# A change to a kernel

A Trainium2 kernel in raw Bass. Each change is traced through the code before it is run; then its result is given, and at the end why.

## The inputs

From the reference program:

~~~python
D_MODEL = 1024
BATCH = 1
SEQ = 256
DEPTH = 1
GRID_W = 64
CTX_LEN = 256
HEAD_DIM = 64
N_Q_HEADS = 8
N_KV_HEADS = 2
Q_PER_KV = N_Q_HEADS // N_KV_HEADS
ATTN_WIDTH = N_Q_HEADS * HEAD_DIM
KV_WIDTH = N_KV_HEADS * HEAD_DIM
WINDOW = 128
BLOCK = 128
ROPE_BASE = 10000.0
ROPE_PAIRS = HEAD_DIM // 4
CONV_WIDTH = D_MODEL // 2
CONV_K = 3
PEER_HEADS = 8
PEER_KEY_DIM = 256
PEER_N_KEYS = 128
PEER_N_EXPERTS = PEER_N_KEYS * PEER_N_KEYS
PEER_TOPK = 16
PEER_CHUNK = 128
N_MOD = 6
EPS = 1e-6
NEG_INF = -1e30
PROJ_SIZES = (ATTN_WIDTH, KV_WIDTH, KV_WIDTH, CONV_WIDTH, CONV_WIDTH, CONV_WIDTH, D_MODEL, D_MODEL)
PROJ_WIDTH = sum(PROJ_SIZES)
PROJ_SPLITS = tuple(int(s) for s in np.cumsum(PROJ_SIZES)[:-1])
KV_START = ATTN_WIDTH
KV_END = ATTN_WIDTH + 2 * KV_WIDTH
DEPTH_2 = 2
N_HEADS = 16
N_KV_HEADS_2 = 4
ROT_DIM = HEAD_DIM // 4
ROPE_THETA = 500000.0
MOBA_BLOCK = 256
MOBA_TOPK = 3
MOBA_QCHUNK = 32
D_FF = 2816
CONV_W = 3
N_A = DEPTH_2 // 2
N_B = DEPTH_2 - N_A
def setup_inputs(seed=0):
    out = dict(first_inputs(seed))
    for name, value in second_inputs(seed + 1).items():
        if name != "x":
            out[name + "_2"] = value
    return out
def setup_inputs(seed=0):
    import zlib
    import numpy as np
    out = dict(_drawn_inputs(seed))
    spreads = {}
    factors = {'attn_sink': 8.0,
     'attn_norm_2': 8.0,
     'kv_norm_2': 8.0,
     'sinks_b_2': 61.225,
     'ffn_norm_2': 4.712,
     'conv_b_2': 8.0,
     'final_norm_2': 8.316}
    for name, (base, spread) in spreads.items():
        noise = np.random.default_rng([zlib.crc32(name.encode()), seed]).standard_normal(out[name].shape)
        drawn = base * np.exp(spread * noise) if base else spread * noise
        out[name] = jnp.asarray(drawn.astype(out[name].dtype))
    for name, factor in factors.items():
        out[name] = (out[name] * factor).astype(out[name].dtype)
    return out
~~~

## The kernel

This version passes the check below. Parts that the changes do not touch are left out, as marked.

~~~python
from contextlib import ExitStack
import numpy as np
import concourse.bass as bass
from concourse import mybir
F32 = mybir.dt.float32
F32R = mybir.dt.float32r
U32 = mybir.dt.uint32
I32 = mybir.dt.int32
ALU = mybir.AluOpType
ACT = mybir.ActivationFunctionType
AX = mybir.AxisListType
P = 128
# ... lines 13 to 16 left out
HD = 64
# ... lines 18 to 23 left out
W_IN_CHUNKS = [2, 0, 1] + list(range(3, 17))
# ... lines 25 to 83 left out
def shape_constants():
    c = np.zeros((P, C_END), np.float32)
    c[:, C_IDENT:C_IDENT + P] = np.eye(P)
    for m in range(P):
        d, base = m % HD, m - m % HD
        quarter, half = HD // 4, HD // 2
        first = (d % half) < quarter
# ... lines 91 to 100 left out
        where = (t // 64 if d < half else t % 64).astype(np.float32)
# ... lines 102 to 118 left out
        self.before = 0
# ... lines 120 to 133 left out
def build(nc, a, out):
    ctx = ExitStack()
    with ctx:
# ... lines 137 to 157 left out
        (wlow,) = over(("wlow", [P, SLOTS, CHUNK], F32R))
        wring = sb("wring", [P, SLOTS, CHUNK])
# ... lines 160 to 203 left out
        banks = ctx.enter_context(nc.psum_tensor("banks", [P, 8, 512], F32))
# ... lines 205 to 248 left out
        scaled, h_ready = sem("scaled"), sem("h_ready")
        kv_made, kv_read = sem("kv_made"), sem("kv_read")
        proj_made, proj_read = sem("proj_made"), sem("proj_read")
        rot_made, roped = sem("rot_made"), sem("roped")
        dup_made, dup_read = sem("dup_made"), sem("dup_read")
        w_rounded, w_split = sem("w_rounded"), sem("w_split")
# ... lines 255 to 294 left out
        def attention_plan(which):
            heads, each = ((HEADS_1, 2), (HEADS_2, 4), (HEADS_2, 4))[which]
            plan = dict(groups=[], which=which)
            for half in range(heads // 8):
                for qb in range(TB):
                    for first in range(8 * half, 8 * half + 8, each):
                        blocks = 4 if which == 0 else qb + 1
                        heads_in = list(range(first, first + each, 2)) + list(range(first + 1, first + each, 2))
                        g = dict(n=group_count[0], first=first, heads=heads_in, qb=qb, blocks=blocks,
                                 half=half, last=first + each == 8 * half + 8)
# ... lines 305 to 307 left out
                        g["sink0"] = (8 * half, None, 8 + 8 * half)[which]
                        plan["groups"].append(g)
# ... lines 310 to 312 left out
                plan.update(q=q2, k=lambda h: k2[:, h // 2, :], v=v2, vcol=lambda h: h * HD, o=o2)
            else:
                plan.update(q=q2, k=lambda h: kdup2[:, h // 4, :], v=v2, vcol=lambda h: (h // 4) * HD, o=o2)
            groups = plan["groups"]
            for i in range(len(groups) + 4):
                if 1 <= i <= len(groups):
                    g = groups[i - 1]
                    g["quads"] = []
                    for _ in range(len(g["heads"]) * g["blocks"] // 4):
                        g["quads"].append((quad_count[0], quad_count[1]))
                        quad_count[0] += 1
                        quad_count[1] += 1
                if 3 <= i < len(groups) + 3 and groups[i - 3]["last"]:
                    g = groups[i - 3]
                    g["finish"], g["finish_quad"] = finish_count[0], quad_count[0]
                    finish_count[0] += 1
                    quad_count[0] += 1
            plan["quads_end"] = quad_count[0]
            return plan
        plans = [attention_plan(n) for n in range(3)]
        every_group = [g for plan in plans for g in plan["groups"]]
        for g in every_group:
            done = [f["finish"] for f in every_group if f["last"] and f["n"] < g["n"] and f["bank"] == g["bank"]]
            g["finish_before"] = done[-1] if done else None
        finish_quads = [g["finish_quad"] for g in every_group if g["last"]]
        def sinks_before(g):
            return sum(f["last"] and f["sink0"] is not None for f in every_group[:g["n"]])
        def exps_before(g):
            return sum(len(f["heads"]) for f in every_group[:g["n"]])
        def norm_bank(norm):
            return banks[:, (4, 5, 4, 6, 5, 6, 6, 6)[norm], 0:T]
        def normed(norm, tiles=KT):
            return norm * KT // 2 + (tiles + 1) // 2
        proj2 = [[("q", n) for n in range(4)] + [("k", n) for n in range(4)] + [("v", n) for n in range(4)],
                 [("k", 0)] + [("q", n) for n in range(4)] + [("v", 0)]]
        def chunk_of(w, n):
            return w[n * P:(n + 1) * P, :]
        chunks = []
        fills = [0] * SLOTS
        splits = 0
        def add(src, used, kts=KT, split=True):
            nonlocal splits
            slot = len_of_ring[0] % SLOTS
            len_of_ring[0] += 1
            c = dict(src=src, used=used, slot=slot, kts=kts, landed=16 * (fills[slot] + 1))
            fills[slot] += 1
            if split:
                c["split"] = splits
                splits += 1
            chunks.append(c)
            return c
        len_of_ring = [0]
        mod_chunks, in_chunks = [], []
        def add_mods(first, last):
            for p in range(first, last):
                mod_chunks.append(add(chunk_of(a["w_mod"], MODS_PE[p]), (mod_rows, p + 1), split=False))
        def mod_bank(p):
# ... lines 370 to 377 stand in the diff
        mix_chunks = [add(chunk_of(a["w_mix_out"], i), (mix_made, 9 + i)) for i in range(4)]
        pq_chunks = [add(chunk_of(a["peer_w_q"], i), (pq_made, i + 1), split=False) for i in range(8)]
        add_mods(ROWS_2, ROWS_3)
        proj2_chunks, wo_chunks, ffn_plan = [], [], []
        for l in range(LAYERS):
            if l == 0:
                srcs = [chunk_of(a["w_qkv_a_2"], i) for i in range(12)]
            else:
                srcs = ([chunk_of(a["w_kv_b_2"], 0)] + [chunk_of(a["w_q_b_2"], i) for i in range(4)] +
                        [chunk_of(a["w_kv_b_2"], 1)])
            done = sum(len(c) for c in proj2_chunks)
            proj2_chunks.append([add(src, (proj2_made, done + i + 1)) for i, src in enumerate(srcs)])
            wo_chunks.append([add(chunk_of((a["w_o_a_2"], a["w_o_b_2"])[l], i), (wo_made, 4 * l + i + 1))
                              for i in range(4)])
            first = splits
            up0 = l * 2 * FF_STEPS
            gate = add(chunk_of(a["w_up_2"], up0), (gate_made, l * FF_STEPS + 1))
            value = add(chunk_of(a["w_up_2"], up0 + FF_STEPS), (value_made, l * FF_STEPS + 1))
            slots = [gate["slot"], value["slot"], len_of_ring[0] % SLOTS]
            ffn_plan.append(dict(slots=slots, fills=[fills[slots[0]] - 1, fills[slots[1]] - 1, fills[slots[2]]],
                                 split=first))
            len_of_ring[0] += 2
            fills[slots[0]] += FF_STEPS
            fills[slots[1]] += FF_STEPS - 1
            fills[slots[2]] += FF_STEPS - 1
            splits += 3 * FF_STEPS - 2
        to_split = [c for c in chunks if "split" in c]
        def half_views(slot, kts, tensor):
            v = tensor[:, slot, :].rearrange("p (k n) -> p k n", k=kts)
            if kts == 2:
                return [v[:, j, :] for j in range(2)]
            n = CHUNK // kts // 2
            return [v[:, :, j * n:(j + 1) * n] for j in range(2)]
        def ffn_split(l, kind, i, last=False):
            base = 2 * ffn_plan[l]["split"]
            if kind == "down":
                return base + 4 + 6 * i + (0 if last else 4)
            return base + (0 if kind == "gate" else 2) + (6 * i - 2 if not isinstance(i, int) or i > 0 else 0)
        block = ctx.enter_context(nc.Block())
        @block.sync
        def _(sp):
            held = [None] * SLOTS
            def load(slot, src, used):
                if held[slot] is not None:
                    sp.wait_ge(*held[slot])
                sp.dma_start(wring[:, slot, :], src).then_inc(landed[slot], 16)
                held[slot] = used
            def load_mod(i):
                sp.dma_start(mod_early[i].rearrange("p k n -> p (k n)"), chunk_of(a["w_mod"], i)).then_inc(mod_in[i], 16)
            for i in range(3):
                load_mod(i)
            sp.dma_start(xT[:, :, :].rearrange("p k t -> p (k t)"), a["x"]).then_inc(x_in, 16)
            for i in range(3, MODS_EARLY):
                load_mod(i)
            sp.dma_start(cT[:, :, :].rearrange("p k t -> p (k t)"), a["ctx"]).then_inc(ctx_in, 16)
            at = 0
            while at < SLOTS:
# ... lines 435 to 437 left out
            for l in range(LAYERS + 1):
                while at < len(chunks):
                    c = chunks[at]
                    if c is in_chunks[5]:
                        sp.wait_ge(h_ready, normed(1))
# ... lines 443 to 474 left out
        def _(pe):
            high_low = ((a_high, a_low), (c_high, c_low), (f_high, f_low))
            def passes(dst, w, x, k, first, last, w_moves=False):
                (wh, wl), (xh, xl) = w, x
                for n, (l, r) in enumerate(((wh, xh), (wh, xl), (wl, xh))):
                    if w_moves:
                        l, r = r, l
                    mm = nc.tensor.matmul(dst, l(k), r(k), start=first and n == 0, stop=last and n == 2)
                return mm
            def tile_pair(bank, c, operand, coming=None, only=(0, 1), columns=0):
                for j in only:
                    if columns % 2 == 0:
                        half = j if c["kts"] == KT else columns // 2
                        if j == 0 or c["kts"] == KT:
                            pe.wait_ge(w_split, 2 * c["split"] + half + 1)
                    at = (columns + j) * P
                    wh, wl = (t[:, c["slot"], :].rearrange("p (k n) -> p k n", k=c["kts"])[:, :, at:at + P]
                              for t in (whigh, wlow))
                    for k in range(c["kts"]):
                        if coming is not None and j == only[0] and k % 2 == 0:
                            pe.wait_ge(coming[0], coming[1] + k // 2 + 1)
                        mm = passes(banks[:, bank, j * T:(j + 1) * T],
                                    (lambda k: wh[:, k, :], lambda k: wl[:, k, :]),
                                    (lambda k: operand[0][:, k, :], lambda k: operand[1][:, k, :]),
                                    k, k == 0, k == c["kts"] - 1)
                return mm
# ... lines 501 to 509 left out
            def token_major(dst, c, operand, tb, lo, width):
                for k in range(KT):
                    mm = passes(dst, tuple((lambda k, t=t: t[:, c["slot"], :].rearrange("p (k n) -> p k n", k=KT)
# ... lines 513 to 521 left out
                    if k % 2 == 0:
                        pe.wait_ge(norm_squares, (norms * KT + k) // 2 + 1)
                    mm = nc.tensor.matmul(norm_bank(norms), averaging, src[:, k, :], start=(k == 0),
                                          stop=(k == KT - 1))
                mm.then_inc(norm_sums, 1)
                norms += 1
            def scale_columns(which):
                pe.wait_ge(scale_ready, which + 1)
                for b in range(TB):
                    mm = nc.tensor.matmul(banks[:, 7, b:b + 1], rstd[0:1, 0, b * P:(b + 1) * P], ones[0:1, 0:1],
                                          start=True, stop=True)
                mm.then_inc(rcol_made, 1)
            def mod_turn(p):
                pe.wait_ge(mod_row_read, p + 1)
                for j in range(2):
                    t = 2 * MODS_PE[p] + j
                    mm = nc.tensor.transpose(banks[:, 7, 2 * t:2 * t + 2], mod_row[:, p % 2, j * P:(j + 1) * P],
                                             ident[0:2, 0:2])
                mm.then_inc(mod_made, 1)
            def mod_chunk(p):
                started = p not in (0, ROWS_1, ROWS_2)
                if started and mod_bank(p) == mod_bank(p - 1):
                    mod_turn(p - 1)
                if p < ROWS_1:
                    pe.wait_ge(mod_in[MODS_PE[p]], 16)
                    w = mod_early[MODS_PE[p]]
                else:
                    c = mod_chunks[p - ROWS_1]
                    pe.wait_ge(landed[c["slot"]], c["landed"])
                    w = wring[:, c["slot"], :].rearrange("p (k n) -> p k n", k=KT)
                for k in range(KT):
                    mm = nc.tensor.matmul(banks[0:2, mod_bank(p), WIDE:2 * WIDE], csil[:, k, :], w[:, k, :],
                                          start=(k == 0), stop=(k == KT - 1))
                mm.then_inc(mod_rows, 1)
                if started and mod_bank(p) != mod_bank(p - 1):
                    mod_turn(p - 1)
                if p + 1 in (ROWS_1, ROWS_2, ROWS_3):
                    mod_turn(p)
            def mod_columns(n):
                pe.wait_ge(mod_added, n + 1)
                for j in range(2):
                    t = 2 * MODS_DVE[n] + j
                    for which in range(2):
                        mm = nc.tensor.matmul(banks[:, 7, 2 * t + which:2 * t + which + 1],
                                              mod_sum[:, n, which, j * P:(j + 1) * P], ones[:, 0:1], start=True,
                                              stop=True)
                mm.then_inc(mod_columns_made, 1)
            pe.wait_ge(cond_ready, 1)
            for p in range(ROWS_1):
                mod_chunk(p)
                if p == 1:
                    norm_sum()
                if p == 3:
                    mod_columns(0)
            mod_columns(1)
            pe.wait_ge(norm_squares, KT)
            norm_sum(ctx_squares)
            def key_value(j, half):
# ... lines 580 to 586 stand in the diff
                    mm = passes(banks[:, 3 + 3 * half, j * T:(j + 1) * T], (lambda k: wh[:, k, :], lambda k: wl[:, k, :]),
                                (lambda k: high_low[j][0][:, k, :], lambda k: high_low[j][1][:, k, :]), k, k == 0,
# ... lines 589 to 603 stand in the diff
                    nc.tensor.matmul(banks[:, 3, 0:T], const[:, C_ROT1:C_ROT1 + P], kraw[:, 0:T], start=True,
                                     stop=True).then_inc(rot_made, 1)
                    pe.wait_ge(proj_read, 2)
                    for g in range(2):
                        nc.tensor.matmul(banks[:, 5 + g, :], const[:, C_ROT1:C_ROT1 + P],
                                         q1[:, 2 * g:2 * g + 2, :].rearrange("p k t -> p (k t)"), start=True,
                                         stop=True).then_inc(rot_made, 1)
                if i == 6:
                    pe.wait_ge(roped, 1)
                    for g in range(2):
                        nc.tensor.matmul(banks[:, 3 + g, :], const[:, C_DUP + g * P:C_DUP + (g + 1) * P], kraw,
                                         start=True, stop=True).then_inc(dup_made, 1)
                if i == 8:
                    pe.wait_ge(roped, 2)
                    for b4 in range(4):
                        mm = nc.tensor.transpose(banks[:, 5, b4 * P:(b4 + 1) * P], kv_turned[:, b4 * P:(b4 + 1) * P], ident)
                    mm.then_inc(kv_made, 1)
            def attention(which):
                plan = plans[which]
                groups = plan["groups"]
                def score(g):
                    pair = g["n"] % 2
                    if g["n"] >= 2:
                        pe.wait_ge(score_read, g["n"] - 1)
                    width = g["blocks"] * P
                    each = len(g["heads"]) // 2
                    for j, h in enumerate(g["heads"]):
                        base = (h % 2) * HD
                        at = (j % each) * width
                        mm = nc.tensor.matmul(banks[:, 2 * pair + j // each, at:at + width],
                                              plan["q"][base:base + HD, h // 2, g["qb"] * P:(g["qb"] + 1) * P],
                                              plan["k"](h)[base:base + HD, 0:width], start=True, stop=True)
                    mm.then_inc(score_made, 1)
                def bank_of(quad):
                    if quad >= 2:
                        pe.wait_ge(quad_copied, quad - 1)
                    return 4 + quad % 2
                def turn(g):
                    for n, (quad, _e) in enumerate(g["quads"]):
                        bank = bank_of(quad)
                        for b in range(4):
                            at = 4 * n + b
                            if at % g["blocks"] == 0:
                                pe.wait_ge(exp_ready, exps_before(g) + at // g["blocks"] + 1)
                            mm = nc.tensor.transpose(banks[:, bank, b * P:(b + 1) * P],
                                                     scores[:, g["n"] % 2, at * P:(at + 1) * P], ident)
                        mm.then_inc(quad_turned, 1)
                def weigh(g):
                    blocks = g["blocks"]
                    if g["first"] % 8 == 0 and g["finish_before"] is not None:
                        pe.wait_ge(o_scaled, g["finish_before"] + 1)
                    for n, (quad, e) in enumerate(g["quads"]):
                        pe.wait_ge(quad_copied, quad + 1)
                        for b in range(4):
                            at = 4 * n + b
                            h = g["heads"][at // blocks]
                            kb = at % blocks
# ... lines 661 to 672 left out
                def wo_part(g, half):
                    if half == 0 and g < 3:
                        pe.wait_ge(score_read, groups[len(groups) - 2 + g // 2]["n"] + 1)
                    c = wo_chunks[which - 1][g]
                    for j in range(2):
                        pe.wait_ge(w_split, 2 * c["split"] + j + 1)
                        for k in range(4 * half, 4 * half + 4):
                            for n, (w, x) in enumerate(((whigh, a_high), (whigh, a_low), (wlow, a_high))):
                                mm = nc.tensor.matmul(
                                    banks[:, g, j * T:(j + 1) * T],
                                    w[:, c["slot"], :].rearrange("p (k n) -> p k n", k=KT)[:, k, j * P:(j + 1) * P],
                                    x[:, k, :], start=(half == 0 and j == 0 and k == 0 and n == 0),
# ... lines 685 to 707 left out
            pe.wait_ge(proj_read, 16)
# ... lines 709 to 713 left out
            for n, c in enumerate(out_chunks):
# ... lines 715 to 718 left out
                for j in range(2):
                    if g >= 4:
                        pe.wait_ge(mix_read, g - 3)
                    mm = tile_pair(g % 4, c, high_low[n // 2], columns=2 * j)
# ... lines 723 to 725 left out
            for i, c in enumerate(mix_chunks):
                mm = tile_pair(g % 4, c, high_low[0], (merge_ready, 0) if i == 0 else None)
# ... lines 728 to 731 left out
            def key_scores(h):
# ... lines 733 to 735 left out
                for b in range(TB):
                    for half in range(2):
                        at = (2 * b + half) * P
                        mm = nc.tensor.matmul(banks[:, 4 + h % 2, at:at + P],
                                              peer_q[:, h % 2, half, b * P:(b + 1) * P], keysT[:, 2 * h + half, :],
# ... lines 741 to 776 left out
            for n in range(ROWS):
                b, k = divmod(n, CHOSEN)
                pe.wait_ge(diag_ready, n + 1)
                for half in range(2):
                    mm = nc.tensor.matmul(banks[:, 2 + 2 * b + half, :], diag[:, n % DIAGS, :],
                                          ring[n % RING][:, D + half * 512:D + (half + 1) * 512],
# ... lines 783 to 798 left out
            for l in range(LAYERS):
# ... lines 800 to 811 left out
                for (kind, c), chunk in zip(proj2[l], proj2_chunks[l]):
# ... lines 813 to 817 left out
                    operand = high_low[2 if l == 1 and kind != "q" else 0]
                    if m >= 3:
                        pe.wait_ge(proj2_read, m - 2)
                    if kind == "v":
                        pe.wait_ge(w_split, 2 * chunk["split"] + 2)
# ... lines 823 to 826 left out
                    else:
                        mm = tile_pair(m % 3, chunk, operand, (h_ready, normed(norm, 0)) if norm else None)
# ... lines 829 to 834 left out
                    if kind != "v":
                        pending.append(m)
# ... lines 837 to 850 left out
                def ffn_up(i, first=False):
                    for s, made, taken in ((0, gate_made, gate_taken), (1, value_made, value_taken)):
                        if not (first and l == 0):
                            pe.wait_ge(taken, i + f0)
                        for j in range(2):
                            pe.wait_ge(w_split, ffn_split(l, ("gate", "value")[s], i) + (j + 1))
                            wh, wl = (t[:, slots[s], :].rearrange("p (k n) -> p k n", k=KT)[:, :, j * P:(j + 1) * P]
                                      for t in (whigh, wlow))
                            for k in range(KT):
                                if first and s == 0 and j == 0 and k % 2 == 0:
                                    pe.wait_ge(h_ready, normed((3, 6)[l], k + 2))
# ... lines 862 to 868 left out
                def ffn_down(i, first=False, last=False):
                    pe.wait_ge(ff_ready, i + (f0 + 1))
                    for kk in range(2):
                        pe.wait_ge(w_split, ffn_split(l, "down", i, last) + (kk + 1))
# ... lines 873 to 875 left out
                        for t in range(KT):
                            for n, (w, g) in enumerate(((wh, gh), (wh, gl), (wl, gh))):
# ... lines 878 to 906 left out
        def _(act):
# ... lines 908 to 912 left out
            def copy(dst, src):
                return nc.scalar.activation(dst, src, ACT.Copy)
            def flat(v):
                return v.rearrange("p k t -> p (k t)")
            def round_weights(slot, kts, landed_value):
# ... lines 918 to 920 left out
                for src, dst in zip(half_views(slot, kts, wring), half_views(slot, kts, whigh)):
                    copy(dst, src).then_inc(w_rounded, 1)
# ... lines 923 to 928 left out
            def square(src, ready, count, step=1, dst=hT):
# ... lines 930 to 932 left out
                for g in range(4):
                    act.wait_ge(ready, count + (g + 1) * step)
                    nc.scalar.activation(dst[:, 2 * g:2 * g + 2, :], src[:, 2 * g:2 * g + 2, :],
                                         ACT.Square).then_inc(norm_squares, 1)
                norms += 1
            def sqrt(norm):
                act.wait_ge(norm_sums, norm + 1)
                nc.scalar.activation(root[:, norm % 2, :], norm_bank(norm), ACT.Sqrt,
                                     bias=const[:, C_EPS:C_EPS + 1]).then_inc(norm_root, 1)
            def square_x(norm):
                square(xT, x_part, 0)
                sqrt(norm)
            def round_gained(part, gain, high):
                for g in range(4):
                    act.wait_ge(x_part, part + g + 1)
                    for k in (2 * g, 2 * g + 1):
                        ins = nc.scalar.activation(high[:, k, :], xT[:, k, :], ACT.Copy, scale=gain[:, k:k + 1])
                    ins.then_inc(h_rounded, 1)
            def columns_out(which):
                act.wait_ge(rcol_made, which + 1)
                copy(rcol, banks[:, 7, 0:TB]).then_inc(rcol_read, 1)
            def rows_out(i):
                act.wait_ge(mod_rows, i + 1)
                if i >= 2:
                    act.wait_ge(mod_made, i - 1)
                copy(mod_row[:, i % 2, :], banks[0:2, mod_bank(i), WIDE:2 * WIDE]).then_inc(mod_row_read, 1)
            act.wait_ge(vec_in, 16)
            nc.scalar.activation(csil[:, :, :].rearrange("p k s -> p s k"),
                                 vcol[:, V_C:V_C + 16].rearrange("p (s k) -> p s k", s=2), ACT.Silu).then_inc(cond_ready, 1)
            for p in range(ROWS_1):
                if p == 1:
                    square(xT, x_in, 16, step=0)
                if p == 2:
                    act.wait_ge(ident_in, 16)
                    sqrt(0)
                if p == 5:
                    act.wait_ge(mod_rows, 1)
                    square(cT, ctx_in, 16, step=0, dst=ctx_squares)
                rows_out(p)
            round_next()
            def shift(dst, count, group, which, high=None):
                for k in range(KT):
                    act.wait_ge(scaled, count + k + 1)
                    ins = nc.scalar.activation(dst[:, k, :], dst[:, k, :], ACT.Identity,
                                               bias=mod[:, group * KT + k, which:which + 1])
                    ins.then_inc(shifted_x if high is not None else shifted, 1)
                    if high is not None and k % 2:
                        act.wait_ge(shifted_x, count + k + 1)
                        copy(high[:, k - 1:k + 1, :], dst[:, k - 1:k + 1, :]).then_inc(h_rounded, 1)
            def round_norm(count, src, high):
                for g in range(4):
                    act.wait_ge(scaled, count + 2 * g + 2)
                    copy(high[:, 2 * g:2 * g + 2, :], src[:, 2 * g:2 * g + 2, :]).then_inc(h_rounded, 1)
            shift(hT, 0, 0, 0, a_high)
            round_next()
            sqrt(1)
            shift(cT, KT, 0, 1, c_high)
            round_next()
            dests = [(q1, 0, ACT.Copy), (q1, 1, ACT.Copy)]
            for d in (gb, gc, gu):
                dests += [(d, 0, ACT.Copy), (d, 1, ACT.Copy)]
            for d in (sg_a, sg_c):
                dests += [(d, j, ACT.Sigmoid) for j in range(4)]
            for i, (dst, j, func) in enumerate(dests):
                if i == 1:
                    act.wait_ge(kv_made, 1)
                    copy(kraw, banks[:, 3, :]).then_inc(kv_read, 1)
                    act.wait_ge(kv_made, 2)
                    copy(kv_turned, banks[:, 6, :]).then_inc(kv_read, 1)
                act.wait_ge(proj_made, i + 1)
                nc.scalar.activation(flat(dst[:, 2 * j:2 * j + 2, :]), banks[:, i % 3, :], func).then_inc(proj_read, 1)
                if i == 7:
                    for g in range(2):
                        act.wait_ge(dup_made, g + 1)
                        copy(kdup1[:, g, :], banks[:, 3 + g, :]).then_inc(dup_read, 1)
                if i == 9:
                    act.wait_ge(kv_made, 3)
                    copy(v1.rearrange("p b n -> p (b n)"), banks[:, 5, :]).then_inc(kv_read, 1)
                    act.wait_ge(angles_ready, 1)
                    nc.scalar.activation(sin2[:, :], tmp[:, 0, 0:T], ACT.Sin)
                    nc.scalar.activation(cos2[:, :], tmp[:, 0, T:2 * T], ACT.Sin).then_inc(tables_ready, 1)
                if i < 14:
                    round_next()
                if i == 10:
                    act.wait_ge(z_made, 1)
                    copy(flat(c_high[:, 0:4, :]), flat(zconv[:, :, :])).then_inc(z_rounded, 1)
            def attention(which):
                plan = plans[which]
                groups = plan["groups"]
                def exps(g):
                    width = g["blocks"] * P
                    act.wait_ge(max_ready, g["n"] + 1)
                    for j, h in enumerate(g["heads"]):
                        part = scores[:, g["n"] % 2, j * width:(j + 1) * width]
                        nc.scalar.activation(part, part, ACT.Exp, bias=lowered[:, g["half"], g["qb"], h % 8:h % 8 + 1],
                                             accum_out=expsum[:, g["half"], g["qb"], h % 8:h % 8 + 1]
                                             ).then_inc(exp_ready, 1)
                    if g["last"] and g["sink0"] is not None:
                        act.wait_ge(sink_shifted, sinks_before(g) + 1)
                        nc.scalar.activation(sinkexp[:, g["half"], g["qb"], :], sinkexp[:, g["half"], g["qb"], :],
                                             ACT.Exp).then_inc(sink_ready, 1)
                def copies(g):
                    for quad, e in g["quads"]:
                        act.wait_ge(quad_turned, quad + 1)
                        if e >= 4:
                            act.wait_ge(pv_made, e - 3)
                        copy(probsT[:, e % 4, :], banks[:, 4 + quad % 2, :]).then_inc(quad_copied, 1)
                def heads_out(g):
                    act.wait_ge(quad_turned, g["finish_quad"] + 1)
                    part = (slice(None), slice(4 * g["half"], 4 * g["half"] + 4), slice(g["qb"] * P, (g["qb"] + 1) * P))
                    copy(plan["o"][part], banks[:, 4 + g["finish_quad"] % 2, :].rearrange("p (t q) -> p t q", t=4)
                         ).then_inc(quad_copied, 1)
                    act.wait_ge(quad_copied, g["finish_quad"] + 1)
                    copy(a_high[part], plan["o"][part]).then_inc(o_rounded, 1)
                for i in range(len(groups) + 4):
                    if i < len(groups):
                        exps(groups[i])
                    if 1 <= i <= len(groups):
                        copies(groups[i - 1])
                    if which == 0:
                        rows_out(ROWS_1 + i)
                    if which > 0 and i == 1:
                        round_next()
                    if 3 <= i < len(groups) + 3 and groups[i - 3]["last"]:
                        heads_out(groups[i - 3])
            attention(0)
            for _ in range(3):
                round_next()
            for g in range(4):
                if g < 2:
                    round_next()
# ... lines 1064 to 1107 left out
            def acc_out(b):
                act.wait_ge(row_used, (b + 1) * CHOSEN)
                for half in range(2):
                    copy(peer_acc[:, b, half * 512:(half + 1) * 512], banks[:, 2 + 2 * b + half, :]
# ... lines 1112 to 1131 left out
            for l in range(LAYERS):
# ... lines 1133 to 1155 left out
                for n, (kind, c) in enumerate(proj2[l]):
# ... lines 1157 to 1174 left out
                if l == 1:
                    act.wait_ge(dup2_made, 4)
                    copy(flat(kdup2[:, :, :]), banks[:, 6:8, :].rearrange("p b n -> p (b n)")).then_inc(dup2_read, 1)
# ... lines 1178 to 1241 left out
        def _(dve):
            step = Steps(dve, dve_step)
            def flat(v):
                return v.rearrange("p k t -> p (k t)")
            V = nc.vector
            def angles():
# ... lines 1248 to 1254 left out
                step.link(V.tensor_scalar(turns, turns, 12582912.0, None, ALU.add))
                step.link(V.tensor_scalar(turns, turns, -12582912.0, None, ALU.add))
                for part in (6.28125, 1.9340515136718750e-3, 1.2556659146e-6):
                    step.link(V.scalar_tensor_tensor(out=ang, in0=turns, scalar=-part, in1=ang, op0=ALU.mult, op1=ALU.add))
# ... lines 1259 to 1261 left out
                V.tensor_scalar(tmp[:, 0, T:2 * T], turns, -1.0, float(np.pi / 2), ALU.mult, ALU.add).then_inc(angles_ready, 1)
            split_next = iter(to_split)
            def low_weights(slot, kts, count):
                for j, (w, high, low) in enumerate(zip(*(half_views(slot, kts, t) for t in (wring, whigh, wlow)))):
                    dve.wait_ge(w_rounded, count + (j + 1))
                    V.tensor_tensor(low, w, high.bitcast(F32), ALU.subtract).then_inc(w_split, 1)
            def low_next():
                c = next(split_next, None)
                if c is not None:
                    low_weights(c["slot"], c["kts"], 2 * c["split"])
            def low_pair(dst, src, high):
                return V.tensor_tensor(dst, src, high.bitcast(F32), ALU.subtract)
# ... lines 1274 to 1276 left out
            def scale(dst, src, i, gain, ready, pairs=None, norm=None):
                def low(g):
                    dve.wait_ge(h_rounded, normed(norm, 2 * g + 2))
                    sl = slice(2 * g, 2 * g + 2)
                    low_pair(pairs[1][:, sl, :], dst[:, sl, :], pairs[0][:, sl, :]).then_inc(h_ready, 1)
                for k in range(KT):
                    V.scalar_tensor_tensor(out=dst[:, k, :], in0=src[:, k, :], scalar=gain[:, k:k + 1],
# ... lines 1284 to 1288 left out
            def low_gained(norm, gain, high, low):
                for g in range(4):
# ... lines 1291 to 1294 left out
                    ins.then_inc(h_ready, 1)
            def modulation(first, last):
                bias = vcol[:, V_BMOD + first:V_BMOD + last].unsqueeze(2).to_broadcast([P, last - first, 2])
                return V.tensor_tensor(mod[:, first:last, :],
                                       banks[:, 7, 2 * first:2 * last].rearrange("p (t s) -> p t s", s=2), bias, ALU.add)
            def gains(n, group, which, norm):
                return V.scalar_tensor_tensor(out=gain1[:, n, :], in0=mod[:, group * KT:(group + 1) * KT, which],
                                              scalar=1.0, in1=vcol[:, norm:norm + KT], op0=ALU.add, op1=ALU.mult)
            def mod_by_rows(n):
                w = mod_early[MODS_DVE[n]]
                dve.wait_ge(mod_in[MODS_DVE[n]], 16)
                for k in range(KT):
                    step.settle()
                    for which in range(2):
# ... lines 1309 to 1311 left out
                        else:
                            ins = V.scalar_tensor_tensor(out=total, in0=w[:, k, :], scalar=csil[:, k, which:which + 1],
                                                         in1=total, op0=ALU.mult, op1=ALU.add)
# ... lines 1315 to 1346 left out
            V.tensor_tensor(kraw[:, 0:T], kraw[:, 0:T], tmp[:, 0, 0:T], ALU.add).then_inc(roped, 1)
            for g in range(2):
# ... lines 1349 to 1355 left out
                V.tensor_tensor(pair, pair, t, ALU.add).then_inc(roped, 1)
# ... lines 1357 to 1362 left out
            dve.wait_ge(proj_read, 8)
            step.link(V.tensor_tensor(flat(gu[:, :, :]), flat(gu[:, :, :]), flat(gc[:, :, :]), ALU.mult))
# ... lines 1365 to 1370 left out
            for k in range(CONV_TILES):
                step.mark(V.scalar_tensor_tensor(out=zconv[:, k, 1:T], in0=gu[:, k, 0:T - 1], scalar=tap(0, k),
                                                 in1=zconv[:, k, 1:T], op0=ALU.mult, op1=ALU.add))
            step.settle()
            for k in range(CONV_TILES):
                step.mark(V.scalar_tensor_tensor(out=zconv[:, k, 0:T - 1], in0=gu[:, k, 1:T], scalar=tap(2, k),
                                                 in1=zconv[:, k, 0:T - 1], op0=ALU.mult, op1=ALU.add))
            step.settle()
            V.tensor_tensor(flat(zconv[:, :, :]), flat(zconv[:, :, :]), flat(gb[:, :, :]), ALU.mult).then_inc(z_made, 1)
# ... lines 1380 to 1382 left out
            low_pair(flat(c_low[:, 0:4, :]), flat(zconv[:, :, :]), flat(c_high[:, 0:4, :])).then_inc(z_ready, 1)
# ... lines 1384 to 1386 left out
            def attention(which):
                groups = plans[which]["groups"]
                def maxima(g):
# ... lines 1390 to 1397 left out
                    for r in range(2):
                        ins = V.scalar_tensor_tensor(
                            out=part[:, r], in0=banks[:, 2 * (n % 2) + r, 0:heads // 2 * width].rearrange(
                                "p (h w) -> p h w", w=width), scalar=SCALE,
                            in1=g["mask"].unsqueeze(1).to_broadcast([P, heads // 2, width]), op0=ALU.mult, op1=ALU.add)
# ... lines 1403 to 1406 left out
                    low = by_parity(lowered[:, g["half"], g["qb"], lo:lo + heads])
# ... lines 1408 to 1413 left out
                    if g["last"] and g["sink0"] is not None:
                        dve.wait_ge(max_ready, n + 1)
                        V.tensor_tensor(sinkexp[:, g["half"], g["qb"], :], lowered[:, g["half"], g["qb"], :],
                                        sinks[:, g["sink0"]:g["sink0"] + 8], ALU.subtract).then_inc(sink_shifted, 1)
                def normalise(g):
                    half, qb = g["half"], g["qb"]
                    dve.wait_ge(exp_ready, exps_before(g) + len(g["heads"]))
                    total = expsum[:, half, qb, :]
                    if g["sink0"] is not None:
                        dve.wait_ge(sink_ready, sinks_before(g) + 1)
                        step.link(V.tensor_tensor(total, total, sinkexp[:, half, qb, :], ALU.add))
# ... lines 1425 to 1431 left out
                def low_out(g):
                    part = (slice(None), slice(4 * g["half"], 4 * g["half"] + 4), slice(g["qb"] * P, (g["qb"] + 1) * P))
# ... lines 1434 to 1451 left out
            for g in range(8):
                dve.wait_ge(mix_made, g + 1)
                sl = slice(2 * (g % 4), 2 * (g % 4) + 2)
                if g < 4:
                    V.tensor_tensor(flat(merged[:, sl, :]), banks[:, g, :], flat(sg_a[:, sl, :]),
# ... lines 1457 to 1459 left out
                else:
                    V.tensor_tensor(tmp[:, g % 2, :], banks[:, g % 4, :], flat(sg_c[:, sl, :]),
                                    ALU.mult).then_inc(mix_read, 1)
                    dve.wait_ge(mix_read, g + 1)
                    V.tensor_tensor(flat(merged[:, sl, :]), flat(merged[:, sl, :]), tmp[:, g % 2, :],
                                    ALU.add).then_inc(merge_made, 1)
                    if g > 4:
                        for j in (g - 5, g - 4)[:1 + (g == 7)]:
                            pair = slice(2 * j, 2 * j + 2)
                            dve.wait_ge(merge_rounded, j + 1)
                            low_pair(flat(a_low[:, pair, :]), flat(merged[:, pair, :]),
                                     flat(a_high[:, pair, :])).then_inc(merge_ready, 1)
                    if g in (6, 7):
                        low_next()
            for g in range(4):
                dve.wait_ge(mix_made, 9 + g)
                for j in range(2):
                    k = 2 * g + j
                    ins = V.scalar_tensor_tensor(out=xT[:, k, :], in0=banks[:, g, j * T:(j + 1) * T],
                                                 scalar=mod[:, 2 * KT + k, 0:1], in1=xT[:, k, :], op0=ALU.mult,
                                                 op1=ALU.add)
# ... lines 1481 to 1514 left out
            def pair_sums(j):
                step.mark(V.tensor_tensor(cand[:, 0:8 * TOPK].rearrange("p (i j) -> p i j", i=8),
                                          top_v[:, 0, 0:8].unsqueeze(2).to_broadcast(three),
                                          top_v[:, 1, :].unsqueeze(1).to_broadcast(three), ALU.add))
                step.mark(V.tensor_tensor(cand[:, 8 * TOPK:PAIRS], top_v[:, 0, 8:16],
                                          top_v[:, 1, 0:1].to_broadcast([P, 8]), ALU.add))
# ... lines 1521 to 1536 left out
            def true_ranks(j):
                step.settle()
                step.mark(V.tensor_tensor(part_f[:, 0, :], part_f[:, 0, :], beyond[:, :], ALU.add))
# ... lines 1540 to 1548 left out
            def key_numbers(j):
                step.settle()
                step.mark(V.tensor_reduce(ids_f[:, :, :], hits[:, :, :, :], AX.X, ALU.add))
            def expert_numbers(j):
                step.settle()
                step.mark(V.scalar_tensor_tensor(out=ids_f[:, 0, :], in0=ids_f[:, 0, :], scalar=float(N_KEYS),
                                                 in1=ids_f[:, 1, :], op0=ALU.mult, op1=ALU.add))
# ... lines 1556 to 1576 left out
            def normalise_shares(g):
                dve.wait_ge(best_exp, g + 1)
                part = shares[:, g * TOPK:(g + 1) * TOPK]
                step.link(V.tensor_reduce(gsum[:, 0, g:g + 1], part, AX.X, ALU.add))
                step.link(V.reciprocal(gsum[:, 1, g:g + 1], gsum[:, 0, g:g + 1]))
                V.tensor_scalar(part, part, gsum[:, 1, g:g + 1], None, ALU.mult).then_inc(share_ready, 1)
            def dot_product(n):
                b, k = divmod(n, CHOSEN)
                dve.wait_ge(row_in[n % RING], 16 * (n // RING + 1))
                V.tensor_tensor_reduce(out=ring[n % RING][:, 0:D], in0=ring[n % RING][:, 0:D], in1=h2tok[:, b, :],
                                       scale=1.0, scalar=0.0, op0=ALU.mult, op1=ALU.add,
                                       accum_out=dots[:, b, k:k + 1]).then_inc(dot_ready, 1)
            def turned_in(b):
                for g in range(2):
                    dve.wait_ge(acc_turned, 2 * b + g + 1)
                    for j in range(4):
                        k = 4 * g + j
                        part = xT[:, k, b * P:(b + 1) * P]
                        ins = V.scalar_tensor_tensor(out=part, in0=banks[:, g, j * P:(j + 1) * P],
                                                     scalar=mod[:, 5 * KT + k, 0:1], in1=part, op0=ALU.mult,
                                                     op1=ALU.add)
# ... lines 1598 to 1651 left out
            for l in range(LAYERS):
# ... lines 1653 to 1662 left out
                for n, (kind, c) in enumerate(proj2[l]):
                    if kind != "v":
                        dst = (q2 if kind == "q" else k2)[:, 2 * c:2 * c + 2, :]
# ... lines 1666 to 1668 left out
                        step.mark(V.tensor_tensor(dst, src, cosb2, ALU.mult))
# ... lines 1670 to 1672 left out
                        V.tensor_tensor(dst, dst, t, ALU.add).then_inc(roped2, 1)
# ... lines 1674 to 1681 left out
                for g in range(4):
                    dve.wait_ge(wo_made, 4 * l + g + 1)
                    ins = V.tensor_tensor(flat(xT[:, 2 * g:2 * g + 2, :]), banks[:, g, :],
                                          flat(xT[:, 2 * g:2 * g + 2, :]), ALU.add)
# ... lines 1686 to 1698 left out
                def taps(i, s, count):
                    begun, done = ((gate_begun, gate_done), (value_begun, value_done))[s]
                    dve.wait_ge(begun, i + (f0 + 1))
                    for back in (1, 2):
                        tap0 = V_CONVW + (l * CONV_W + 2 - back) * 2 * FF_TILES + s * FF_TILES
                        for j in range(2):
                            ins = V.scalar_tensor_tensor(
                                out=cbuf[:, s, j, back:T], in0=ubuf[:, s, j, 0:T - back],
                                scalar=vcol[:, bass.ds(i * 2 + (tap0 + j), 1)], in1=cbuf[:, s, j, back:T],
                                op0=ALU.mult, op1=ALU.add)
# ... lines 1709 to 1738 left out
                for g in range(4):
                    ins = V.tensor_tensor(flat(xT[:, 2 * g:2 * g + 2, :]), banks[:, g, :],
                                          flat(xT[:, 2 * g:2 * g + 2, :]), ALU.add)
# ... lines 1742 to 1749 left out
def vectors(v):
# ... lines 1751 to 1754 left out
    for part, end in zip(order, [8, V_BMOD, V_N1, V_N2, V_FINAL1, V_CONV1, V_KVN, V_FINAL2, V_FINAL2 + KT, V_ATTN, V_FFN,
                                 V_CONVB, V_CONVB + LAYERS * 2 * FF_TILES, V_CONVW, V_END]):
        rows.append(np.zeros((end - at, P), np.float32) if part is None else part.reshape(end - at, P))
# ... lines 1758 to 1762 left out
NAMES = ["w_mod", "w_in", "w_attn_out", "w_conv_out", "w_mix_out", "peer_w_q", "w_qkv_a_2", "w_o_a_2", "w_kv_b_2",
         "w_q_b_2", "w_o_b_2", "w_up_2", "w_down_2"]
COLUMN_CHUNKS = {"w_mod": WIDE, "w_in": WIDE, "w_attn_out": 512, "w_conv_out": 512, "w_mix_out": WIDE, "peer_w_q": WIDE,
# ... lines 1766 to 1795 left out
~~~

## The check

Each version is built for the chip and then run in the instruction-level simulator with its race detector on. The run must end, and the outputs must be finite and agree with the reference within bounds. A version can fail by a data race, a semaphore race, a deadlock, NaN or inf, wrong values, a read of memory that it has not written, or a refusal by the build. The simulator fills memory that was never written with NaN and refuses most reads of bytes that still belong to an earlier tile. The race detector takes semaphore waits and drains, with what follows from them, as order. Queue order serves between TensorE's matmuls and transposes, except in the row-tile case below; on another engine it does not order a compute instruction's write after an earlier compute instruction's read, whatever the distance. It also counts as data races, when nothing orders them, two engines on one PSUM bank and 32-partition quadrant, reads included; two matmuls from different row tiles of one tiling mode into one bank and quadrant; and two Pool instructions in which different Q7 cores both read or both write the same 16 partitions, the cores being counted from each operand's start partition. A wait on an engine's compute instruction covers its earlier compute instructions. Most reads of SBUF or PSUM bytes last written under another tensor's name are refused, padding included.

## Change 1, to the kernel above

~~~diff
--- before.py
+++ after.py
@@ -370,8 +370,10 @@
             if p >= ROWS_2:
                 return 6
             return 7 if ROWS_1 <= p else p % 2
-        for i, c in enumerate(W_IN_CHUNKS):
-            in_chunks.append(add(chunk_of(a["w_in"], c), (proj_made, i) if i else (kv_made, 2)))
+        in_order = [1, 0] + list(range(2, len(W_IN_CHUNKS)))
+        for i in in_order:
+            in_chunks.append(add(chunk_of(a["w_in"], W_IN_CHUNKS[i]), (proj_made, i) if i else (kv_made, 2)))
+        in_chunks[0:2] = in_chunks[1], in_chunks[0]
         add_mods(ROWS_1, ROWS_2)
         out_chunks = [add(chunk_of(w, i), (mix_made, 4 * b + 2 * i + 2), kts=4)
                       for b, w in enumerate((a["w_attn_out"], a["w_conv_out"])) for i in range(2)]
@@ -580,7 +582,7 @@
                 c = in_chunks[0]
                 wh, wl = (t[:, c["slot"], :].rearrange("p (k n) -> p k n", k=KT)[:, :, half * P:(half + 1) * P]
                           for t in (whigh, wlow))
-                pe.wait_ge(w_split, half + 1)
+                pe.wait_ge(w_split, 2 * c["split"] + half + 1)
                 for k in range(KT):
                     if k % 2 == 0 and half == 0:
                         pe.wait_ge(h_ready, normed(j, k + 2))
@@ -589,15 +591,14 @@
                                 k == KT - 1)
                 if j == 1:
                     mm.then_inc(kv_made, 1)
-            key_value(0, 0)
-            key_value(0, 1)
             for i in range(16):
                 if i == 1:
-                    key_value(1, 0)
-                    key_value(1, 1)
+                    for j in range(2):
+                        key_value(j, 0)
+                        key_value(j, 1)
                 if i >= 3:
                     pe.wait_ge(proj_read, i - 2)
-                mm = tile_pair(i % 3, in_chunks[i + 1], high_low[0])
+                mm = tile_pair(i % 3, in_chunks[i + 1], high_low[0], (h_ready, 0) if i == 0 else None)
                 mm.then_inc(proj_made, 1)
                 if i == 3:
                     pe.wait_ge(kv_read, 2)
~~~

### Trace

1. The hunks, in order.
 - Hunk 1: the loop that fills `in_chunks` now calls `add` in the order 1, 0, 2, …, 16, then swaps the first two list entries. It touches ring slots, `landed`, `split` numbers, the `used` pairs on `proj_made`/`kv_made`, and the order of `chunks`.
 - Hunk 2: the `w_split` wait in `key_value` changes from `half + 1` to `2 * c["split"] + half + 1`.
 - Hunk 3: both `key_value(0, …)` calls move from before the loop to `i == 1`, ahead of `key_value(1, …)`. `tile_pair` at i = 0 gains `coming=(h_ready, 0)`. Banks 0, 3 and 6 are touched, with `h_ready`, `kv_made` and `proj_made`.

2. Hunk 1, run by hand. `len_of_ring` is 0 and `fills` is zero.
 - First trip, i = 1: source chunk `W_IN_CHUNKS[1]` = 0, used `(proj_made, 1)`, slot 0, landed 16, split 0.
 - Second trip, i = 0: source chunk 2, used `(kv_made, 2)`, slot 1, landed 16, split 1.
 - Third trip, i = 2: source chunk 1, used `(proj_made, 2)`, ring position 2, split 2, as before.
 - Last trip, i = 16: source chunk 16, split 16, as before.

 The right side of `in_chunks[0:2] = in_chunks[1], in_chunks[0]` is built before the assignment. So `in_chunks[0]` is the key/value chunk and `in_chunks[1]` the first query chunk. `chunks` was appended inside `add` and is not swapped, so SP loads slot 0 with the query chunk first.

3. Do the consumers read the intended weights? `key_value` takes `in_chunks[0]`, which is slot 1 with source chunk 2. `tile_pair` at i = 0 takes `in_chunks[1]`, which is slot 0 with source chunk 0, and `dests[0]` is `(q1, 0, …)`. Both address by `c["slot"]`, so the contents match the slots.

4. Do ACT and DVE still split in matching order? DVE uses `split_next = iter(to_split)`, and `to_split` follows `chunks`; its count is `2 * c["split"]`, hence 0 for slot 0 and 2 for slot 1. The body of `round_next` is left out. Successive splits still go to slots 0, 1, 2, …, with the same `landed` values, so whatever `wlow` overlays is written in the same slot sequence as before. Only the contents of slots 0 and 1 have changed places.

5. Hunk 2: is the threshold right? `w_split` reaches 1 and 2 for split 0, and 3 and 4 for split 1. `key_value` waits for 2·1 + 0 + 1 = 3 and 2·1 + 1 + 1 = 4. The old `half + 1` would have passed on the query chunk's halves; the new expression closes that. `tile_pair` at i = 0 waits for 2·0 + 0 + 1 = 1 at j = 0 and 2 at j = 1. `half_views` with kts = KT gives column halves, and each consumer reads the half it waits for.

6. Hunk 3: who orders `tile_pair`'s reads of `a_high` and `a_low` at i = 0, now that `key_value(0, 0)` no longer runs first? The call passes `(h_ready, 0)`. Inside, `pe.wait_ge(coming[0], coming[1] + k // 2 + 1)` at j = 0 gives 1, 2, 3, 4 at k = 0, 2, 4, 6.
 - The removed protection was `normed(0, k + 2)` = (k + 3) // 2, which is 1, 2, 3, 4 at the same k.
 - `low(g)` increments `h_ready` once per pair, after waiting for `h_rounded`, so value g + 1 covers k = 2g and 2g + 1.
 - j = 1 comes later on the PE queue, after the wait for 4. i = 1 onwards needs no new wait.

7. `key_value(j, …)` at i = 1. For j = 0 the waits are again 1 to 4, already met. For j = 1 they are `normed(1, k + 2)` = 4 + (k + 3) // 2 = 5 to 8, as before. half = 1 follows half = 0 on the same queue in each trip.

8. PSUM bank 0 is now written before the key/value matmuls. Could ACT still be reading it? `rows_out(p)` reads bank p % 2 for p < `ROWS_1`. The last `mod_chunk` ends with `mod_turn(p)`, whose `pe.wait_ge(mod_row_read, p + 1)` needs every early row copied. That wait precedes the loop, so banks 0 and 1 are free. Norms 0 and 1 use banks 4 and 5, and the columns use bank 7.

9. Banks 3 and 6 under the new order. `key_value(0, 0)` fills bank 3 columns 0:256, `key_value(0, 1)` bank 6 columns 0:256, then j = 1 fills columns 256:512 of each. In the Trainium skill's page on PSUM, a first matmul clears the written bits of the whole bank in its quadrants, not the data. Each j = 0 group has issued its last matmul before the j = 1 start in that bank, so no open group loses its sum. PE matmuls complete in program order by the skill's TensorE page, so `kv_made` 1 covers bank 3 and 2 covers bank 6. ACT reads them only after those values, and later writes to banks 3, 5 and 6 at i = 3 wait for `kv_read` 2.

10. Slot release. Slot 0's next load waits for `proj_made` ≥ 1, raised by the last matmul of tile 0, the only PE reader of that slot. Slot 1's next load waits for `kv_made` ≥ 2, raised by `key_value(1, 1)`, the last reader of the key/value weights. The `wring` readers on ACT and DVE precede `w_split`, which PE awaited. Overwriting `whigh` and `wlow` follows through `landed` and `w_rounded`. The order holds in both slots.

11. Could slot 0 now be refilled too early for anything else, since it formerly waited for `kv_made` 2? `wring` comes from `sb` rather than `over`. The SP wait `if c is in_chunks[5]` still meets position 5. Lines 435 to 437 and 443 to 474 are left out, so an unrelated load leaning on the old slot 0 wait cannot be examined. Position 1's slot restores the same `kv_made` wait one ring load later.

12. Is there a cycle? PE tile 0 needs split 0 and `h_ready` 4. ACT supplies the first by its first `round_next()`, before `shift(hT, …)`, and the roundings for the second in that shift.
 - `key_value(0, …)` needs split 1, fed by ACT's second `round_next()`; `key_value(1, …)` needs `h_ready` 8, fed by `sqrt(1)` and `shift(cT, …)`. `sqrt(1)` needs the context norm sum, which PE issues before the loop.
 - ACT then waits for `proj_made` 1 and only at its i = 1 for `kv_made` 1 and 2. PE issues in that same order.
 - Formerly tile 0 needed split 1 and preceded `key_value(1, …)`, so DVE had to supply split 1 before any `kv_made` then too. `proj_made` 1 now needs less than before, and `kv_made` 2 needs the same set.
 - Rounding of a refilled slot: with three slots, chunk 3 is rounded after ACT's i = 0 and needs `proj_made` 1, already met. Chunk 4, after i = 1, needs `kv_made` 2, also met. More slots only push these later.

13. Does any printed wait use `proj_made` or `proj_read` 1 to infer that `key_value(0, …)` has ended? PE's i = 3 wait is its own queue. ACT's i = 0 copy reads bank 0 only. From `proj_made` 2 on, all four key/value groups lie earlier on PE. DVE's lines 1315 to 1346 are partly left out; the printed rotary add works on `kraw`, which follows `kv_made` through ACT.

14. Weighing. No fault was found. The riskiest new access is tile 0's first read of `a_high`/`a_low` and slot 0, closed by `(h_ready, 0)` together with `2 * c["split"] + half + 1` in `tile_pair`. The next is the key/value split number, closed by hunk 2. The remaining doubt is in the omitted SP and DVE lines. The forecast is that the version passes.

Verdict before the run: it passes the check (chance of passing: 91 in 100).

### Result

The version passed the check. It also gave the right result on a Trainium2 chip.

## Why change 1 passed

A near version failed with a data race:

~~~text
RaceCondition: Single-core race (core 0)
READ(wlow) without proper synchronization with prior op WRITE(wring) that updates landed0 to 32, but this READ only waited on landed0 >= 16. The prior op is SDMA packets on HWDGE queue of SP (qSPDynamicHW) engines 0,1,2,3,4,5,6,7,8,9,10,11,12,13,14,15 (#14 on engine 0).
Prior Instruction I-67 :  SP DMACopy wait:S[w_split]>=2 out=[dt.float32@wring_set:[[6144, 128], [1, 2048]]] in=[dt.float32@in_w_in_set+786432:[[2048, 128], [1, 2048]]] queue=qSPDynamicHW mode=Copy oob_is_err=True cce_op=AluOpType.bypass single_packet=False ant_dge_precooked=True  update:S[landed0]+=16
[cut]
~~~

From that version to this one (the hunks that bear on the fault; one other is left out):

~~~diff
--- before.py
+++ after.py
@@ -371,6 +371,8 @@
                 return 6
             return 7 if ROWS_1 <= p else p % 2
-        for i, c in enumerate(W_IN_CHUNKS):
-            in_chunks.append(add(chunk_of(a["w_in"], c), (proj_made, i) if i else (w_split, 2)))
+        in_order = [1, 0] + list(range(2, len(W_IN_CHUNKS)))
+        for i in in_order:
+            in_chunks.append(add(chunk_of(a["w_in"], W_IN_CHUNKS[i]), (proj_made, i) if i else (kv_made, 2)))
+        in_chunks[0:2] = in_chunks[1], in_chunks[0]
         add_mods(ROWS_1, ROWS_2)
         out_chunks = [add(chunk_of(w, i), (mix_made, 4 * b + 2 * i + 2), kts=4)
@@ -581,5 +583,5 @@
                 wh, wl = (t[:, c["slot"], :].rearrange("p (k n) -> p k n", k=KT)[:, :, half * P:(half + 1) * P]
                           for t in (whigh, wlow))
-                pe.wait_ge(w_split, half + 1)
+                pe.wait_ge(w_split, 2 * c["split"] + half + 1)
                 for k in range(KT):
                     if k % 2 == 0 and half == 0:
@@ -590,13 +592,12 @@
                 if j == 1:
                     mm.then_inc(kv_made, 1)
-            key_value(0, 0)
-            key_value(0, 1)
             for i in range(16):
                 if i == 1:
-                    key_value(1, 0)
-                    key_value(1, 1)
+                    for j in range(2):
+                        key_value(j, 0)
+                        key_value(j, 1)
                 if i >= 3:
                     pe.wait_ge(proj_read, i - 2)
-                mm = tile_pair(i % 3, in_chunks[i + 1], high_low[0])
+                mm = tile_pair(i % 3, in_chunks[i + 1], high_low[0], (h_ready, 0) if i == 0 else None)
                 mm.then_inc(proj_made, 1)
                 if i == 3:
~~~

The easiest place to break was the release of the key/value chunk's ring slot. Its readers on PE end only with `key_value(1, 1)`, which reads `whigh` and `wlow` through `c["slot"]`. The pair `(kv_made, 2)` makes SP's next load into that slot wait for exactly that matmul.

The near version used `(w_split, 2)` instead, with the key/value chunk in slot 0. Its message shows this: the SP DMACopy carries `wait:S[w_split]>=2`, writes `wring_set`, and raises `landed0` to 32, while a READ of `wlow` had only waited on `landed0 >= 16`. Two splits done means that `wring` has been consumed by ACT and DVE, but not that PE has finished with `wlow`. The message checks the `wlow` read against the DMA's write of `wring`, so the two likely share bytes; the lines that define `sb` and `over` are left out. The reader is likely a `key_value` matmul, as the message does not name it.

The deciding rule comes from the message and the check: semaphore waits or drains, with what follows from them, must order a ring load's overwrite after another engine's last read. In the passing version slot 0 holds the first query chunk, released by `(proj_made, 1)`, and slot 1 the key/value chunk. The new `2 * c["split"] + half + 1` and `(h_ready, 0)` keep the swapped order's reads behind their producers.

The trace in hindsight. The forecast was right. Step 10 decided it: `(proj_made, 1)` and `(kv_made, 2)` each follow the slot's last PE reader. Two of its reasons are false. Step 11, leaning on "`wring` comes from `sb` rather than `over`", treats `wring` as separate storage. That does not show separate bytes, since the near version's message sets a `wlow` read against a `wring` write; step 10's release covers it anyway. Step 10's "Overwriting `whigh` and `wlow` follows through `landed` and `w_rounded`" fails for `wlow` on the same point: the message names the load into `wring` itself as the conflicting write, so only the release wait before that load protects PE's reads of `wlow`.

Step 12, "Formerly tile 0 needed split 1 and preceded `key_value(1, …)`", holds: its index was `in_chunks[1]`, then split 1.

Steps 4, 11 and 13 rested on left-out lines (`round_next`, the SP loads, DVE's rotary); the pass settles those doubts for the simulator, and the right result was also seen on the chip.

To carry over. When a ring load's release condition or order changes, check that the semaphore it waits on follows the last reader of every buffer on those bytes, the split copies included, and that split counts follow the new order.
